# A change to a kernel

A Trainium2 kernel in Tile. Each change is traced through the code before it is run; then its result is given, and at the end why.

## The inputs

From the reference program:

~~~python
D_MODEL = 1024
BATCH = 1
SEQ = 1024
DEPTH = 1
GRID_W = 64
CTX_LEN = 256
N_HEADS = 8
HEAD_DIM = 64
ATTN_W = N_HEADS * HEAD_DIM
WIN_ROWS_MAX = 8
WIN_COLS = 16
FOURIER_GROUPS = 4
FOURIER_GROUP_DIM = 64
FOURIER_W = FOURIER_GROUPS * FOURIER_GROUP_DIM
CONV_W = 256
CONV_K = 31
N_BRANCHES = 3
NORM_EPS = 1e-6
IN_SIZES = (ATTN_W,) * 4 + (FOURIER_W,) * 2 + (CONV_W,) * 3 + (D_MODEL,) * N_BRANCHES
IN_W = sum(IN_SIZES)
kernel_name = 'hybrid_natten_fourier_conformer_prefix_block'
_drawn_inputs = setup_inputs
def setup_inputs(seed: int = 0) -> dict:
    key = jax.random.key(seed)
    ks = jax.random.split(key, 20)
    def nrm(k, shape, s):
        return jax.random.normal(k, shape, jnp.float32) * s
    return {
        'x': nrm(ks[0], (BATCH, SEQ, D_MODEL), 1.0),
        'c': nrm(ks[1], (BATCH, D_MODEL), 1.0),
        'ctx': nrm(ks[2], (BATCH, CTX_LEN, D_MODEL), 1.0),
        'c_ctx': nrm(ks[3], (D_MODEL,), 1.0),
        'w_mod': nrm(ks[4], (DEPTH, D_MODEL, 3 * D_MODEL), 0.5 * D_MODEL ** -0.5),
        'b_mod': nrm(ks[5], (DEPTH, 3 * D_MODEL), 0.01),
        'g_pre': 1.0 + nrm(ks[6], (DEPTH, D_MODEL), 0.02),
        'g_post': 1.0 + nrm(ks[7], (DEPTH, D_MODEL), 0.02),
        'w_in': nrm(ks[8], (DEPTH, D_MODEL, IN_W), D_MODEL ** -0.5),
        'rpb': nrm(ks[9], (DEPTH, N_HEADS, 2 * WIN_ROWS_MAX - 1, 2 * WIN_COLS - 1), 0.5),
        'w_four': nrm(ks[10], (DEPTH, FOURIER_W, FOURIER_W), FOURIER_W ** -0.5),
        'conv_dw': nrm(ks[11], (DEPTH, CONV_K, CONV_W), CONV_K ** -0.5),
        'conv_db': nrm(ks[12], (DEPTH, CONV_W), 0.01),
        'conv_ln_g': 1.0 + nrm(ks[13], (DEPTH, CONV_W), 0.02),
        'conv_ln_b': nrm(ks[14], (DEPTH, CONV_W), 0.01),
        'w_pw': nrm(ks[15], (DEPTH, CONV_W, CONV_W), CONV_W ** -0.5),
        'p_attn': nrm(ks[16], (DEPTH, ATTN_W, D_MODEL), ATTN_W ** -0.5),
        'p_four': nrm(ks[17], (DEPTH, FOURIER_W, D_MODEL), FOURIER_W ** -0.5),
        'p_conv': nrm(ks[18], (DEPTH, CONV_W, D_MODEL), CONV_W ** -0.5),
        'w_out': nrm(ks[19], (DEPTH, D_MODEL, D_MODEL), D_MODEL ** -0.5),
    }
def setup_inputs(seed=0):
    import zlib
    import numpy as np
    out = dict(_drawn_inputs(seed))
    spreads = {}
    factors = {'b_mod': 5.172,
     'g_pre': 6.523,
     'g_post': 25.982,
     'rpb': 5.323,
     'conv_db': 50.985,
     'conv_ln_g': 39.654,
     'conv_ln_b': 64.0}
    for name, (base, spread) in spreads.items():
        noise = np.random.default_rng([zlib.crc32(name.encode()), seed]).standard_normal(out[name].shape)
        drawn = base * np.exp(spread * noise) if base else spread * noise
        out[name] = jnp.asarray(drawn.astype(out[name].dtype))
    for name, factor in factors.items():
        out[name] = (out[name] * factor).astype(out[name].dtype)
    return out
~~~

## The kernel

This version passes the check below. Parts that the changes do not touch are left out, as marked.

~~~python
import math
from contextlib import ExitStack
import numpy as np
import concourse.bass as bass
import concourse.tile as tile
from concourse import mybir
from concourse._compat import with_exitstack
from concourse.masks import make_identity
F32 = mybir.dt.float32
F32R = mybir.dt.float32r
BF16 = mybir.dt.bfloat16
AF = mybir.ActivationFunctionType
ALU = mybir.AluOpType
PSUM = bass.MemoryType.PSUM
DRAM = bass.MemoryType.DRAM
P = 128
D = 1024
T = 1024
TC = 256
KT = D // P
EPS = 1e-6
NEG = -1.0e30
GW = 64
ROWS = T // GW
# ... lines 25 to 32 left out
COL_BSH, COL_BSC, COL_GPRE, COL_C, COL_DB, COL_LG, COL_LB, COL_DW = 0, 8, 16, 24, 32, 34, 36, 38
NCOL = COL_DW + 2 * CONV_K
def dap(ap, offset, dims):
    return bass.AP(tensor=ap.tensor, offset=ap.offset + offset, ap=dims)
# ... lines 37 to 39 left out
def block_kernel(ctx: ExitStack, tc: tile.TileContext, x, ctxt, cvec, cctx, wmodt, wgate,
                 rows2, cols, w_in, rpbp, w_four, w_pw, pst, w_out, masks, bdc, bds, dcos, dsin, out):
    nc = tc.nc
    pe, act, dve, pool, sp = nc.tensor, nc.scalar, nc.vector, nc.gpsimd, nc.sync
    def after(later, earlier):
        tc.add_manual_dep(later.ins, earlier.ins.name,
                          mybir.DependencyInfo(mybir.DependencyClass.NoSync, mybir.DependencyReason.DATA),
                          reason="issue order")
    def pools(stack, **kw):
        return stack.enter_context(tc.tile_pool(reuse_waits="tile", **kw))
    dpool = ctx.enter_context(tc.tile_pool(name="dpool", bufs=1, space=DRAM))
    vd = dpool.tile([T + TC, D], F32, name="vd")
# ... lines 52 to 57 stand in the diff
    hp = pools(hstack, name="hp", bufs=1)
    colt = cst.tile([P, NCOL], F32, name="colt")
    sp.dma_start(colt, cols)
    ident = cst.tile([P, P], F32, name="ident")
    make_identity(nc, ident)
    mhalf = cst.tile([P, 1], F32, name="mhalf")
    pool.memset(mhalf, -0.5)
    ones = cst.tile([P, P], F32, name="ones")
    pool.memset(ones, 1.0)
    hb = cst.tile([P, 4], F32, name="hb")
# ... lines 68 to 73 stand in the diff
    held = []
    state = {"raw": 0, "spl": 0}
    def wreq(ap, k, n, parts=1, lo=None):
        wq.append([ap, k, n, None, None, None, parts, lo])
        return len(wq) - 1
    def emit_raw(i):
        while state["raw"] <= min(i, len(wq) - 1):
            e = wq[state["raw"]]
            t = wp.tile([P, e[1], e[2]], F32, tag="raw", bufs=2, name=f"raw{state['raw']}")
            sp.dma_start(t, e[0])
            e[3] = t
            state["raw"] += 1
    def emit_split(i):
        while state["spl"] <= min(i, len(wq) - 1):
            j = state["spl"]
            emit_raw(j)
            e = wq[j]
# ... lines 91 to 98 stand in the diff
                for op, prev in zip(ops, held):
                    after(op, prev)
            state["spl"] += 1
    def wget(i):
        emit_split(i)
        emit_raw(i + 1)
        emit_split(i + 1)
        emit_raw(i + 2)
        return wq[i][4], wq[i][5]
    def wcol(c0, parts=1):
        return wreq(w_in[:, c0:c0 + P].rearrange("(k p) c -> p k c", p=P), KT, P, parts)
    def mm3(ps, wh, wl, mh, ml, start, stop, **kw):
        pe.matmul(ps, wh, mh, start=start, stop=False, **kw)
        pe.matmul(ps, wh, ml, start=False, stop=False, **kw)
        pe.matmul(ps, wl, mh, start=False, stop=stop, **kw)
    def tokens_half(pm, wh, wl, half):
        ps = pm.tile([P, 512], F32, tag="m", name="ps")
        s = slice(half * 512, half * 512 + 512)
        for k in range(KT):
            mm3(ps, wh[:, k], wl[:, k], hh[k][:, s], hl[k][:, s], k == 0, k == KT - 1)
# ... lines 119 to 122 left out
        ps = None
# ... lines 124 to 127 left out
    def wv(ch, kk):
        return wreq(w_in[kk * 512:(kk + 1) * 512, V0 + ch * 256:V0 + ch * 256 + 256]
                    .rearrange("(k p) c -> p k c", p=P), 4, 256, 2)
    def wdft(m, ch):
        return wreq(m[:, ch * 256:(ch + 1) * 256].rearrange("(k p) c -> p k c", p=P), 4, 256, 2)
    i_s = [[0, 0, 0] for _ in range(8)]
# ... lines 134 to 149 left out
    plan = [["s0", "s1", "q1", "s2"], ["k2", "g0", "q2", "s3"], ["k3", "g1", "q3", "s4"],
            ["g2", "s5", "g3", "s6"]]
    for what in sum(plan, []) + ["s7"]:
        n = int(what[1])
        if what[0] == "k":
            i_k[n] = wcol(K0 + n * P)
        elif what[0] == "q":
            i_q[n] = wcol(Q0 + n * P)
        elif what[0] == "g":
            i_ga[n] = wcol(GA0 + n * P)
        else:
            i_s[n][2] = wcol(SC0 + n * P)
    i_f = [wcol(SF0 + d * P) for d in (4, 5)]
    pairs = []
# ... lines 164 to 173 stand in the diff
    pz = pools(stm, name="pz", bufs=2)
    pst0 = pools(st, name="pst0", bufs=2, space=PSUM)
    ps0 = pools(st, name="ps0", bufs=1, space=PSUM)
    sman = ExitStack()
    sman.enter_context(tc.manual_schedule(engines={
        mybir.EngineType.PE, mybir.EngineType.Activation, mybir.EngineType.DVE, mybir.EngineType.Pool,
        mybir.EngineType.SP}))
    H = (slice(0, 512), slice(512, 1024))
    def wide(tag, name):
        return wp.tile([P, KT, P], F32, tag=tag, name=name).rearrange("p k c -> p (k c)")
    def row_load(src, tag):
        r = wide("wlo", f"sr_{tag}")[0:1]
        sp.dma_start(r, src)
        return r, p0.tile([P, D], F32, name=f"sb_{tag}")
    def row_act(b, h, ps):
        act.activation(b[:, H[h]], ps, AF.Tanh, scale=0.5)
    def row_end(b, h, ps):
        dve.scalar_tensor_tensor(out=b[:, H[h]], in0=b[:, H[h]], scalar=1.0, in1=ps, op0=ALU.add, op1=ALU.mult)
    def row_half(r, b, h):
        ps = pst0.tile([P, 512], F32, tag="tp", name="ps")
        pe.matmul(ps, ones[0:1, :], r[:, H[h]], start=True, stop=True)
# ... lines 195 to 197 left out
    def load_mod(kt):
        wts[kt] = []
        for s in range(2):
            if kt < 5:
                t = pz.tile([P, D], F32, tag="wmod", name="wt", bufs=NB)
            else:
                t = p0.tile([P, D], F32, tag=f"x{2 * (kt - 5) + s}", name="wt")
            sp.dma_start(t, wmodt[s * D + kt * P:s * D + (kt + 1) * P, :])
            wts[kt].append(t)
    def modulation(kt, row, av, sv, which=(0, 1)):
        m = pz.tile([P, 1], F32, tag="mm", name="m")
        for s in which:
            jk = pz.tile([P, D], F32, tag="junk", name="jk", bufs=1)
            dve.tensor_tensor_reduce(out=jk, in0=wts[kt][s], in1=row, scale=0.5,
                                     scalar=colt[:, 8 * s + kt:8 * s + kt + 1],
                                     op0=ALU.mult, op1=ALU.add, accum_out=m if s else sv[:, kt:kt + 1])
        if 1 in which:
            dve.scalar_tensor_tensor(out=av[:, kt:kt + 1], in0=m, scalar=1.0,
                                     in1=colt[:, COL_GPRE + kt:COL_GPRE + kt + 1], op0=ALU.add, op1=ALU.mult)
    def norm_load(src, i, pl):
        xt = pl.tile([P, D], F32, tag=f"x{i}", name=f"x{i}")
        sp.dma_start(xt, src[i * P:(i + 1) * P, :])
        return xt
    def norm_scale(xt, pl, jp, jtag, eng=None):
        jk = jp.tile([P, D], F32, tag=jtag, name="sq", bufs=1)
        ms = pl.tile([P, 1], F32, tag="ms", name="ms", bufs=3)
        if eng is dve:
            dve.tensor_tensor_reduce(out=jk, in0=xt, in1=xt, scale=1.0 / D, scalar=EPS, op0=ALU.mult,
                                     op1=ALU.add, accum_out=ms)
        else:
            ss = pl.tile([P, 1], F32, tag="ss", name="ss", bufs=3)
            act.activation(jk, xt, AF.Square, accum_out=ss)
            dve.tensor_scalar(out=ms, in0=ss, scalar1=1.0 / D, scalar2=EPS, op0=ALU.mult, op1=ALU.add)
        rs = pl.tile([P, 1], F32, tag="rs", name="rs", bufs=3)
        pool.tensor_tensor(out=rs, in0=ms, in1=mhalf, op=ALU.pow)
        return lambda: dve.tensor_scalar(out=xt, in0=xt, scalar1=rs, scalar2=None, op0=ALU.mult)
    av = cst.tile([P, KT], F32, name="av")
    sv = cst.tile([P, KT], F32, name="sv")
    avc = cst.tile([P, KT], F32, name="avc")
    svc = cst.tile([P, KT], F32, name="svc")
    NB, XK = 11, (4, 5, 6)
    w0 = {}
    c_ps = [[ps0.tile([P, 512], F32, name=f"c{c}_{h}") for h in range(2)] for c in range(3)]
    def w0_load(k):
        w0[k] = [pz.tile([P, 384], F32, tag="w0r", name="wr", bufs=3)]
        sp.dma_start(w0[k][0], w_in[k * P:(k + 1) * P, CA0:CA0 + 384])
    def w0_split(k):
        w0[k] += [pz.tile([P, 384], F32R, tag=f"w0{x}", name=f"w0{x}", bufs=3) for x in "hl"]
        split(*w0[k])
    xT = {}
    def turn(k, h):
        tp = pst0.tile([P, 512], F32, tag="tp", name="tp")
        for i in range(4):
            pe.transpose(tp[:, i * P:(i + 1) * P], xts[h * 4 + i][:, k * P:(k + 1) * P], ident)
        if h == 0:
            if k < 6:
                xT[k] = wide(("raw", "whi", "wlo")[k // 2], f"xT{k}")
            elif k == 6:
                xT[k] = p0.tile([P, D], F32, tag="sq", name="xT6", bufs=1)
            else:
                xT[k] = pz.tile([P, D], F32, tag="wmod", name="xT7", bufs=NB)
        act.copy(xT[k][:, H[h]], tp)
    h32s = {}
    def h_mod(k, h, eng):
        t = h32s[k, h] = pz.tile([P, 512], F32, tag="h32", name="h32", bufs=3)
        src = xT[k][:, H[h]]
        if eng is act:
            act.activation(t, src, AF.Identity, scale=av[:, k:k + 1], bias=sv[:, k:k + 1])
        else:
            dve.tensor_scalar(out=t, in0=src, scalar1=av[:, k:k + 1], scalar2=sv[:, k:k + 1],
                              op0=ALU.mult, op1=ALU.add)
    def h_split(k, h, eng=None):
        split(h32s.pop((k, h)), hh[k][:, H[h]], hl[k][:, H[h]], eng)
    def h_part(k, h, eng=None, meng=act):
        h_mod(k, h, meng)
        h_split(k, h, eng)
    def c_part(k, h):
        _, wh, wl = w0[k]
        for lo in range(2):
            for c in range(3):
                cs = slice(c * P, (c + 1) * P)
                if lo:
                    pe.matmul(c_ps[c][h], wh[:, cs], hl[k][:, H[h]], start=False, stop=k == KT - 1)
                else:
                    pe.matmul(c_ps[c][h], wh[:, cs], hh[k][:, H[h]], start=k == 0, stop=False)
                    pe.matmul(c_ps[c][h], wl[:, cs], hh[k][:, H[h]], start=False, stop=False)
    crow, xrow = row_load(cvec, "c"), row_load(cctx, "x")
    xts = [norm_load(x, i, p0) for i in range(4)]
    load_mod(0)
    w0_load(0)
    xts += [norm_load(x, i, p0) for i in range(4, 8)]
# ... lines 289 to 293 left out
    def scales(i, eng=None):
        return norm_scale(xts[i], p0, p0 if eng is None else pz, "sq" if eng is None else "junk", eng)
# ... lines 296 to 298 left out
    for h in range(2):
        pe.matmul(c_ps[1 + h][1], ones[0:1, :], xrow[0][:, H[h]], start=True, stop=True)
# ... lines 301 to 395 left out
        act.activation(th, cb, AF.Tanh, scale=0.5)
# ... lines 397 to 421 left out
        for _ in range(n):
# ... lines 423 to 452 left out
    def gate_tile(wi, pmx, tmp, pre, post):
        wh, wl = wget(wi)
        for h in range(2):
# ... lines 456 to 461 left out
            def gate(th=th, ps=ps, s=s):
# ... lines 463 to 466 left out
    def col_tile(wi, use):
        wh, wl = wget(wi)
# ... lines 469 to 473 left out
    def value_part(ch, wi, tiles):
        wh, wl = wget(i_v[ch][wi])
# ... lines 476 to 493 left out
    def context_keys(p):
        wh, wl = wget(i_kc[p])
        ps = pm.tile([P, 256], F32, tag="m", name="ps")
# ... lines 497 to 502 left out
    def dft_part(ch, i, eo):
        wh, wl = wget(i_dft[ch][i])
        eo.append(pm.tile([P, 2, 256], F32, tag="m", name="eo"))
# ... lines 506 to 512 left out
        for m in range(2):
            pse, pso = eo[0][:, m], eo[1][:, m]
# ... lines 515 to 551 left out
        for _ in range(n):
# ... lines 553 to 570 left out
        act.activation(h32, tp, AF.Identity, scale=avc[:, k:k + 1], bias=svc[:, k:k + 1])
# ... lines 572 to 578 left out
    def half_load(src, shape, tag, bp, b2, rtag=None):
# ... lines 580 to 588 left out
    ef, of, alt = [], [], []
# ... lines 590 to 604 left out
    def fold_alt(c):
# ... lines 606 to 611 left out
        ah, al = bp.tile([P, 2], F32R, name=f"ah{c}"), bp.tile([P, 2], F32R, name=f"al{c}")
# ... lines 613 to 644 left out
        ps = pt_.tile([P, 2], F32, tag="t", name="ps")
# ... lines 646 to 653 left out
    for _ in main:
# ... lines 655 to 686 left out
    def k_tile(p):
        kst = a1.tile([P, 2, T], F32R, tag="kst", name="kst", bufs=2)
        wh, wl = wget(i_k[p])
# ... lines 690 to 695 left out
    def q_tile(p):
        wh, wl = wget(i_q[p])
        for h in range(2):
            qd = a1.tile([P, 2, 2, 4, P], F32R, tag="qd", name="qd", bufs=3)
            for v in tokens_half(pm, wh, wl, h):
# ... lines 701 to 703 left out
                def put(h_, a, b, v=v, qd=qd):
                    src = v[a:a + 64].rearrange("p (r j c) -> p j r c", r=8, j=4)
                    def dst(q0, hl_):
                        return qd[q0:q0 + 64, hl_, h_, :, ::-1].rearrange("p j (r c) -> p j r c", r=8)
                    act.copy(dst(a, 0), src)
                    def low():
                        pool.tensor_copy(dst(b, 0), f32(dst(a, 0)))
                        dve.tensor_tensor(out=dst(a, 1), in0=src, in1=f32(dst(a, 0)), op=ALU.subtract)
                        dve.tensor_tensor(out=dst(b, 1), in0=src, in1=f32(dst(a, 0)), op=ALU.subtract)
                    defer(1, low)
# ... lines 714 to 749 left out
        mean = pt_.tile([P, 512], F32, tag="sw", name="mean")
# ... lines 751 to 758 left out
    for h in range(2):
        adv(4)
        pv_ = psc.tile([P, 4, 2], F32, tag="sc", name="pv_")
        for t in range(4):
            ts_ = slice(t * P, (t + 1) * P)
# ... lines 764 to 789 left out
            ps = psw.tile([P, 512], F32, tag="sw", name="ps")
# ... lines 791 to 795 left out
    for _ in main:
# ... lines 797 to 803 left out
    def s_tile(d):
        wh, wl = wget(i_s[d][2])
# ... lines 806 to 813 left out
    def ga_tile(p):
        if p == 3:
            wh, wl = wget(i_ga[p])
# ... lines 817 to 830 left out
    live = {}
# ... lines 832 to 839 left out
    def scores(p, a, j, h_):
# ... lines 841 to 843 left out
        r0 = 4 * a
        if h_ == 0:
            vt = a2.tile([P, 3, 256], F32R, tag="vt", name="vt", bufs=2)
            for g in range(3):
                sp.dma_start(f32(vt[0:4 * W, g]),
                             dap(vd[0:1, 0:1], ((r0 + 4 * g) * GW + C) * D + p * 256,
                                 [[GW * D, 4], [D, W], [1, 256]]))
# ... lines 851 to 853 left out
        pw_ = psw.tile([P, n], F32, tag="sw", name="pw_")
        mov = kst[:, h_].rearrange("p (r c) -> p r c", c=GW)[:, r0:r0 + 12, C:C + W]
# ... lines 856 to 862 left out
    def exps(p, a, j, h_):
        n = 12 * WJ[j]
        pcs, pw_ = live.pop(("ps", p, a, j, h_))
# ... lines 866 to 869 left out
        dve.tensor_tensor_reduce(out=sb_, in0=pw_, in1=bias.rearrange("p r w -> p (r w)"), scale=1.0,
                                 scalar=mx[:, 0:1], op0=ALU.add, op1=ALU.max, accum_out=mx[:, 1:2])
        nm = a2.tile([P, 1], F32, tag="nm", name="nm", bufs=3)
        dve.tensor_scalar(out=nm, in0=mx[:, 1:2], scalar1=-1.0, scalar2=None, op0=ALU.mult)
        pr = a2.tile([P, n + TC], F32, tag="pr", name="pr", bufs=3)
        sums = a2.tile([P, 2], F32, tag="sums", name="sums", bufs=3)
        act.activation(pr[:, n:n + TC], pcs, AF.Exp, bias=nm, accum_out=sums[:, 1:2])
        act.activation(pr[:, 0:n], sb_, AF.Exp, bias=nm, accum_out=sums[:, 0:1])
        live["pr", p, a, j, h_] = pr, sums
    def norm(p, a, j, h_):
# ... lines 880 to 883 left out
        dve.tensor_scalar(out=pr, in0=pr, scalar1=rc, scalar2=None, op0=ALU.mult)
    def bands(j):
        return ((P, 0, 5),) if WJ[j] == 32 else ((4 * WJ[j], 0, 3), (P, 3, 5))
    def turn(p, a, j, h_):
        n, kw = 12 * WJ[j], 4 * WJ[j]
        pr, _ = live.pop(("pr", p, a, j, h_))
        tp = ppt.tile([P, 8, P], F32, tag="tp", name="tp")
        for b in range(5):
            src = pr[:, b * kw:(b + 1) * kw] if b < 3 else pr[:, n + (b - 3) * P:n + (b - 2) * P]
            pe.transpose(tp[0:(kw if b < 3 else P), b], src, ident)
# ... lines 894 to 897 left out
    def turn_lo(p, a, j, h_):
        pt, tp = live["pt", p, a, j, h_]
        for q, b0, b1 in bands(j):
            dve.tensor_tensor(out=pt[0:q, b0:b1, 1], in0=tp[0:q, b0:b1], in1=f32(pt[0:q, b0:b1, 0]),
                              op=ALU.subtract)
    def weighted(p, a, j, h_):
        vc = kv[p][2]
        kw = 4 * WJ[j]
        vt, (pt, _) = live["vt", p, a, j], live.pop(("pt", p, a, j, h_))
# ... lines 907 to 919 left out
    def join(p, a, j, h_):
        s_, t_ = live["t"]
        o = live.pop(("o", p, a, j, h_))
# ... lines 923 to 926 left out
        dst = attn[p].rearrange("p (r c) -> p r c", c=GW)[:, 8 * a:8 * a + 8, 16 * j:16 * j + 16]
        pool.tensor_tensor(out=dst, in0=t_[:, 0:P][:, ::-1].rearrange("p (r c) -> p r c", c=16),
                           in1=t_[:, P:2 * P][:, ::-1].rearrange("p (r c) -> p r c", c=16), op=ALU.add)
    cman = ExitStack()
# ... lines 931 to 939 left out
    for i in range(NU + 4):
        n = i % 16
        if n == 0:
            for _ in cur:
                pass
            if i < NU:
                cur, left = fill_pair(i // 16), 8 * len(plan[i // 16])
                if i > 0:
                    attn.append(aop.tile([P, T], F32, tag="attn", name=f"attn{i // 16}", bufs=2))
# ... lines 949 to 967 left out
        for _ in range(share):
            next(cur, None)
        at(3, weighted)
    now[0] = None
    for h in range(2):
        s = slice(h * 512, h * 512 + 512)
        pool.tensor_tensor(out=attn[3][:, s], in0=attn[3][:, s], in1=th3[h], op=ALU.mult)
    sp.dma_start(fcd[3], attn[3])
    cman.close()
    ats.close()
    fx.close()
# ... lines 979 to 989 stand in the diff
        return gp.tile([P, T], F32R, tag=f"g{i}", name=name)
    tsum = {n: [slot(4 * i + j, f"t{n}{j}") for j in range(4)] for i, n in enumerate((2, 3, 4))}
    bop = {(1, 1): [(hh[k][:, H[0]], hl[k][:, H[0]]) for k in range(4)],
           (2, 1): [(hh[4 + k][:, H[0]], hl[4 + k][:, H[0]]) for k in range(4)],
           (2, 2): [(hh[4 + k][:, H[1]], hl[4 + k][:, H[1]]) for k in range(4)],
           1: [(hh[k][:, H[1]], hl[k][:, H[1]]) for k in range(4)]}
    for n in (2, 3, 4):
        bop[n] = [(tsum[n][k // 2][:, H[k % 2]], tsum[n][2 + k // 2][:, H[k % 2]]) for k in range(4)]
    MG = (6, 5, 4, 3, 2, 7, 1, 0)
    ts = {}
    def parts(k):
        return [[f32(v) for v in bop[i][k]] for i in ((1, 1), 1, (2, 1), (2, 2))]
    def h_sums(k):
        (b11, l11), (b12, l12), _, (b22, l22) = parts(k)
        for n in (1, 2, 3, 0):
            i = 4 * k + (n - 1) % 4
            ts[n, k] = mg[MG[i // 2]][:, H[i % 2]]
        t0, t1, t2, t3 = (ts[n, k] for n in range(4))
        dve.tensor_tensor(out=t0, in0=b12, in1=l12, op=ALU.add)
        pool.tensor_tensor(out=t2, in0=b22, in1=l22, op=ALU.add)
        dve.tensor_tensor(out=t1, in0=t0, in1=b11, op=ALU.subtract)
        dve.tensor_tensor(out=t1, in0=t1, in1=l11, op=ALU.subtract)
        pool.tensor_tensor(out=t3, in0=t2, in1=t0, op=ALU.subtract)
        dve.tensor_tensor(out=t2, in0=t2, in1=t1, op=ALU.subtract)
    def h_last(k):
        b21, l21 = parts(k)[2]
        t2 = ts[4, k] = ts[2, k]
        pool.tensor_tensor(out=t2, in0=b21, in1=t2, op=ALU.subtract)
        pool.tensor_tensor(out=t2, in0=t2, in1=l21, op=ALU.add)
    def h_split(n, *ks):
# ... lines 1020 to 1025 stand in the diff
        dst = [v[:, 4 * j:4 * j + 4] for v in hl_]
# ... lines 1027 to 1036 stand in the diff
        put(n, "a12", a12, c0, 1)
    def wsum(n, i):
# ... lines 1039 to 1046 stand in the diff
        put(n, "s1", ops[n, 0], c1, 0)
        put(n, "s2", ops[n, 1], c1, 1)
    def prep_c(n):
        c2 = wtile(f"c2{n}")
# ... lines 1051 to 1068 stand in the diff
            dve.tensor_copy(t, ps)
        return t
    def emit_th(row, h, src):
        th = d2.tile([P, 512], F32, tag="th", name="th", bufs=2)
# ... lines 1073 to 1078 stand in the diff
            act.activation(mg[d + i][:, s], src, AF.Tanh, scale=0.5)
        elif kind == "s":
            emit_th(thd[d + i], h, src)
        else:
            th = d2.tile([P, 512], F32, tag="th", name="th", bufs=2)
            act.activation(th, src, AF.Tanh, scale=0.5)
# ... lines 1085 to 1092 stand in the diff
    def step(n, what):
# ... lines 1094 to 1119 stand in the diff
    allman = ExitStack()
    allman.enter_context(tc.manual_schedule(engines={
        mybir.EngineType.PE, mybir.EngineType.Activation, mybir.EngineType.DVE, mybir.EngineType.Pool,
        mybir.EngineType.SP}))
    def reg(i, h):
        emit_th(thd[12 + i], h, run(tokens_half(pm, *wf[i], h)))
    state["lo"] = dve
    wf = [wget(w) for w in i_f]
    del state["lo"]
    h_sums(0)
# ... lines 1130 to 1142 left out
    prep_a(0)
# ... lines 1144 to 1146 left out
    wsum(0, 0)
    wsum(0, 1)
    reg(1, 0)
    prep_b(0)
    wsum(0, 2)
    wsum(0, 3)
    prep_c(0)
# ... lines 1154 to 1156 left out
    order = [0, 1, 2, 3, 4, 5, 6, 7, 12, 13, 15, 14, 8, 9, 10, 11]
    gh, gl = [], []
    def stack_load():
        for k in range(8):
            for t, s in zip((hh, hl), H):
                sp.dma_start(f32(t[k][:, H[0]]), fcd[k][:, s])
    def stack_in(*ks):
        for k in ks:
            gh.append(slot(order[2 * k], f"gh{k}"))
            gl.append(slot(order[2 * k + 1], f"gl{k}"))
# ... lines 1167 to 1173 stand in the diff
    prep_d(0)
    go(0, "p1")
    h_split(3, 2, 3)
    go(0, "p2", "p5")
    h_split(4, 0, 1)
    go(0, "p6")
    prep_a(1)
    h_split(4, 2, 3)
    wsum(1, 0)
    wsum(1, 1)
    for r in range(4, 8):
        sp.dma_start(mg[r], fcd[r])
    go(0, "p3")
    go(1, "p1")
    prep_b(1)
    wsum(1, 2)
    wsum(1, 3)
    go(0, "p7", "g7")
    go(1, "p2")
    prep_c(1)
    go(0, "p4")
    prep_d(1)
    for n in range(1, NP):
        more = n + 1 < NP
        if n > 1:
            go(n, "p1", "p2")
        if not more:
            stack_load()
        go(n, "p6")
        if more:
            prep_a(n + 1)
            wsum(n + 1, 0)
            wsum(n + 1, 1)
        else:
            stack_in(0, 1)
            state["lo"] = dve
            emit_split(i_p[0])
        go(n, "p5")
        go(n, "p7")
        if more:
            go(n, "g7")
            prep_b(n + 1)
            wsum(n + 1, 2)
            wsum(n + 1, 3)
        else:
            stack_in(2, 3)
            go(n, "g7")
        go(n, "p3")
        if more:
            prep_c(n + 1)
        else:
            stack_in(4)
        go(n, "p4")
# ... lines 1227 to 1235 stand in the diff
            for b in (1, 2):
                th[b, h] = tmp("th") if b == 1 else d2.tile([P, 512], F32, tag="sw", name="th", bufs=4)
                sp.dma_start(th[b, h], thd[d + 8 * (b == 1)][:, H[h]])
        for h in range(2):
            s = H[h]
            th[0, h] = mg[d][:, s]
            for b, (k0, k1) in enumerate(((0, 4), (4, 6), (6, 8))):
                ps = bank("ps")
                for k in range(k0, k1):
                    mm3(ps, wh[:, k], wl[:, k], gh[k][:, s], gl[k][:, s], k == k0, k == k1 - 1)
# ... lines 1246 to 1336 stand in the diff
    m = np.full((P, 6, 384), NEG, np.float32)
    for a in range(2):
        for jt, (j, W, C) in enumerate(((0, 24, 0), (1, 32, 8), (3, 24, 40))):
            v = m[:, a * 3 + jt, :12 * W].reshape(8, 16, 12, W)
            for r in range(8):
                rs = min(max(8 * a + r - 4, 0), ROWS - 8) - 4 * a
                for c in range(16):
                    cs = min(max(16 * j + c - 8, 0), GW - 16) - C
                    v[7 - r, 15 - c, rs:rs + 8, cs:cs + 16] = 0.0
    return m
def _constants():
# ... lines 1348 to 1352 left out
    for i in range(2):
        s = slice(64 * i, 64 * i + 64)
        bc[s, s], bs[s, s] = np.cos(pd) / 256.0, np.sin(pd) / 256.0
    return [a.astype(np.float32) for a in (bc, bs, np.cos(ph), np.sin(ph))]
def kernel(**inputs):
# ... lines 1358 to 1360 left out
    def col(v, n):
        return v.reshape(n, P).T
# ... lines 1363 to 1367 left out
    arrays = {
        "x": g["x"][0], "ctx": g["ctx"][0], "c": g["c"], "c_ctx": g["c_ctx"][None],
        "wmodt": wm[:, :2 * D].T, "wgate": wm[:, 2 * D:],
        "rows2": np.stack([bm[2 * D:], g["g_post"][0]])[None],
        "cols": np.concatenate([col(bm[:D], 8), col(bm[D:2 * D], 8), col(g["g_pre"][0], 8), col(g["c"][0], 8),
                                col(g["conv_db"][0], 2), col(g["conv_ln_g"][0], 2), col(g["conv_ln_b"][0], 2),
                                dw[:, :P].T, dw[:, P:].T], axis=1),
        "w_in": g["w_in"][0], "rpbp": rpbp, "w_four": g["w_four"][0], "w_pw": g["w_pw"][0],
        "pst": np.concatenate([g["p_attn"][0], g["p_four"][0], g["p_conv"][0]]),
        "w_out": g["w_out"][0], "masks": _masks(), "bdc": bc, "bds": bs, "dcos": dc, "dsin": dsn,
# ... lines 1378 to 1380 left out
    for name, a in arrays.items():
        a = np.ascontiguousarray(a)
        feed[f"in_{name}_dram"] = a
        aps.append(nc.dram_tensor(f"in_{name}_dram", a.shape, mybir.dt.from_np(a.dtype), kind="ExternalInput").ap())
    o = nc.dram_tensor("out_0_dram", (T, D), F32, kind="ExternalOutput").ap()
# ... lines 1386 to 1388 left out
    return r.results[0]["out_0_dram"].reshape(1, T, D)
~~~

## The check

Each version is built for the chip and then run in the instruction-level simulator with its race detector on. The run must end, and the outputs must be finite and agree with the reference within bounds. A version can fail by a data race, a semaphore race, a deadlock, NaN or inf, wrong values, a read of memory that it has not written, or a refusal by the build. The simulator fills memory that was never written with NaN and refuses most reads of bytes that still belong to an earlier tile. Tile gives a tile its slot at its first write; tiles of one tag take their slots in the order in which the code first writes them, while other ready work may be reordered; a deadlock over slots is found when the kernel is built. The race detector takes semaphore waits and drains, with what follows from them, as order. Queue order serves between TensorE's matmuls and transposes, except in the row-tile case below; on another engine it does not order a compute instruction's write after an earlier compute instruction's read, whatever the distance. It also counts as data races, when nothing orders them, two engines on one PSUM bank and 32-partition quadrant, reads included; two matmuls from different row tiles of one tiling mode into one bank and quadrant; and two Pool instructions in which different Q7 cores both read or both write the same 16 partitions, the cores being counted from each operand's start partition. A wait on an engine's compute instruction covers its earlier compute instructions. Most reads of SBUF or PSUM bytes last written under another tensor's name are refused, padding included.

## Change 1, to the kernel above

~~~diff
--- before.py
+++ after.py
@@ -52,6 +52,7 @@
     fcd = dpool.tile([8, P, T], F32, name="fcd")
     thd = dpool.tile([16, P, T], F32, name="thd")
     rsd = dpool.tile([1, T], F32, name="rsd")
+    wsd = dpool.tile([8, P, 1024], F32, name="wsd")
     cst = ctx.enter_context(tc.tile_pool(name="cst", bufs=1))
     wp = ctx.enter_context(tc.tile_pool(name="wp", bufs=2))
     hstack = ctx.enter_context(ExitStack())
@@ -68,6 +69,7 @@
     dve.tensor_scalar(out=hb, in0=colt[:, COL_LG:COL_LG + 4], scalar1=0.5, scalar2=None, op0=ALU.mult)
     hh = [hp.tile([P, T], F32R, tag=f"hh{k}", name=f"hh{k}") for k in range(KT)]
     hl = [hp.tile([P, T], F32R, tag=f"hl{k}", name=f"hl{k}") for k in range(KT)]
+    WB = (0, 2, 4, 5, 6, 3, 7)
     def split(src, hi, lo, lo_eng=None):
         return act.copy(hi, src), (lo_eng or pool).tensor_tensor(out=lo, in0=src, in1=f32(hi), op=ALU.subtract)
     wq = []
@@ -91,8 +93,11 @@
             if e[6] == 0:
                 state["spl"] += 1
                 continue
-            e[4] = wp.tile([P, e[1], e[2]], F32R, tag="whi", name=f"whi{j}")
-            e[5] = wp.tile([P, e[1], e[2]], F32R, tag="wlo", name=f"wlo{j}")
+            if len(e) > 8:
+                e[4], e[5] = e[8]()
+            else:
+                e[4] = wp.tile([P, e[1], e[2]], F32R, tag="whi", name=f"whi{j}")
+                e[5] = wp.tile([P, e[1], e[2]], F32R, tag="wlo", name=f"wlo{j}")
             for i in range(e[6]):
                 ks = slice(i * e[1] // e[6], (i + 1) * e[1] // e[6])
                 ops = split(e[3][:, ks], e[4][:, ks], e[5][:, ks], e[7] or state.get("lo"))
@@ -164,10 +169,20 @@
     for kind, d, c0 in ([("s", 14, SF0 + 6 * P), ("g", 6, GC0), ("g", 4, GF0)]
                         + [("a", d, SA0 + d * P) for d in range(0, 8, 2)]):
         pairs.append((kind, d, [wcol(c0 + i * P, 0) for i in range(2)]))
+    i_w = []
+    def wblock(i):
+        b, j = WB[i // 2], i % 2
+        ap = (w_out[(b // 2) * 512 + j * 256:(b // 2) * 512 + j * 256 + 256, (b % 2) * 512:(b % 2) * 512 + 512]
+              .rearrange("(k p) c -> p k c", p=P) if b < 4 else
+              wsd[2 * (b - 4) + j].rearrange("p (k c) -> p k c", k=2))
+        i_w.append(wreq(ap, 2, 512))
+        wq[-1].append(lambda: wdst(i))
     for d in range(8):
         i_p[d] = wreq(pst[:, d * P:(d + 1) * P].rearrange("(k p) c -> p k c", p=P), KT, P)
-    i_o1 = [wreq(w_out[kk * 256:(kk + 1) * 256, 0:512].rearrange("(k p) c -> p k c", p=P), 2, 512)
-            for kk in range(4)]
+        for _ in range(2 if d in (4, 5, 6) else 0):
+            wblock(len(i_w))
+    for i in range(6, 14):
+        wblock(i)
     st = ExitStack()
     stm = ExitStack()
     p0 = pools(stm, name="p0", bufs=1)
@@ -979,11 +994,13 @@
     ao_stack.close()
     ms_ = ExitStack()
     mp = pools(ms_, name="mp", bufs=1, side="right")
-    mg = [mp.tile([P, T], F32, name=f"mg{d}") for d in range(8)]
+    mgt = [mp.tile([P, 4, T], F32, name=f"mg{i}") for i in range(2)]
+    mg = [mgt[d // 4][:, d % 4] for d in range(8)]
     ds = ExitStack()
     gp = pools(ds, name="gp", bufs=1)
-    d2 = pools(ds, name="d2", bufs=5)
     pm = pools(ds, name="pmd", bufs=8, space=PSUM)
+    d2s = ExitStack()
+    d2 = pools(d2s, name="d2", bufs=5)
     def tmp(name):
         return d2.tile([P, 512], F32, tag="tmp", name=name)
     def slot(i, name):
@@ -1020,6 +1037,7 @@
         for k in ks:
             split(ts[n, k], *bop[n][k], pool if n == 4 else dve)
     ops = {}
+    NP = len(pairs)
     def wtile(nm):
         return [wp.tile([P, KT, P], F32R, tag=t, name=nm) for t in ("whi", "wlo")]
     def put(n, name, src, hl_, j):
@@ -1027,10 +1045,15 @@
         split(src, *dst, dve)
         ops[n, name] = dst
     def blocks(n):
+        if n >= NP:
+            c0, c1 = ((n - NP + 4 * i) * P for i in range(2))
+            return (mgt[0][:, :, c0:c0 + P], mgt[1][:, :, c0:c0 + P],
+                    mgt[0][:, :, c1:c1 + P], mgt[1][:, :, c1:c1 + P])
         r0, r1 = (wq[i][3] for i in pairs[n][2])
         return r0[:, 0:4], r0[:, 4:8], r1[:, 0:4], r1[:, 4:8]
     def prep_a(n):
-        emit_raw(pairs[n][2][1])
+        if n < NP:
+            emit_raw(pairs[n][2][1])
         a11, a12, _, _ = blocks(n)
         c0 = wtile(f"c0{n}")
         put(n, "a11", a11, c0, 0)
@@ -1039,8 +1062,9 @@
         a11, a12, a21, a22 = blocks(n)
         i0, i1, op = ((a21, a22, ALU.add), (ops.get((n, 0)), a11, ALU.subtract), (a11, a21, ALU.subtract),
                       (a12, ops.get((n, 1)), ALU.subtract))[i]
-        t = d2.tile([P, 512], F32, tag="sw", name=f"w{i}", bufs=4).rearrange("p (k c) -> p k c", k=4)
-        (pool if n else dve).tensor_tensor(out=t, in0=i0, in1=i1, op=op)
+        t = (d2 if n < NP else d3).tile([P, 512], F32, tag="sw", name=f"w{i}", bufs=4 if n < NP else 3)
+        t = t.rearrange("p (k c) -> p k c", k=4)
+        (pool if n % NP else dve).tensor_tensor(out=t, in0=i0, in1=i1, op=op)
         ops[n, i] = t
     def prep_b(n):
         c1 = [slot(12 + i, f"c1{n}").rearrange("p (k c) -> p k c", k=8) for i in range(2)]
@@ -1051,18 +1075,20 @@
         put(n, "s3", ops[n, 2], c2, 0)
         put(n, "s4", ops[n, 3], c2, 1)
     def prep_d(n):
-        c3 = slot(14, f"c3{n}").rearrange("p (k c) -> p k c", k=8)
+        c3 = (slot(14, f"c3{n}") if n < NP else hp.tile([P, T], F32R, tag="hl7", name=f"c3{n}"))
+        c3 = c3.rearrange("p (k c) -> p k c", k=8)
         c3 = c3[:, 0:4], c3[:, 4:8]
         put(n, "a22", blocks(n)[3], c3, 0)
-        emit_raw(pairs[n][2][1] + 2)
+        if n < NP:
+            emit_raw(pairs[n][2][1] + 2)
     def product(ps, n, a, b, start):
         ah, al = ops[n, a]
         for k in range(4):
-            mm3(ps, ah[:, k], al[:, k], *bop[b][k], start and k == 0, k == 3, skip_group_check=True)
+            mm3(ps, ah[:, k], al[:, k], *(bop if n < NP else wop)[b][k], start and k == 0, k == 3, skip_group_check=True)
     def bank(name):
         return pm.tile([P, 512], F32, tag="m", name=name)
-    def snap(ps, eng, name):
-        t = tmp(name)
+    def snap(n, ps, eng, name):
+        t = tmp(name) if n < NP else d3.tile([P, 512], F32, tag="tmp", name=name, bufs=3)
         if eng is act:
             act.copy(t, ps)
         else:
@@ -1073,6 +1099,9 @@
         act.activation(th, src, AF.Tanh, scale=0.5)
         sp.dma_start(row[:, H[h]], th)
     def emit_gate(n, i, h, src):
+        if n >= NP:
+            emit_out(n, i, h, src)
+            return
         kind, d, _ = pairs[n]
         s = H[h]
         if kind == "a":
@@ -1085,8 +1114,8 @@
             dve.scalar_tensor_tensor(out=th, in0=th, scalar=1.0, in1=src, op0=ALU.add, op1=ALU.mult)
             pool.tensor_tensor(out=mg[d + i][:, s], in0=mg[d + i][:, s], in1=th, op=ALU.mult)
             sp.dma_start(fcd[d + i][:, s], mg[d + i][:, s])
-    def add(eng, a, b, name):
-        t = tmp(name)
+    def add(n, eng, a, b, name):
+        t = tmp(name) if n < NP else d3.tile([P, 512], F32, tag="c", name=name, bufs=4)
         eng.tensor_tensor(out=t, in0=a, in1=b, op=ALU.add)
         return t
     px = {}
@@ -1094,26 +1123,26 @@
         if what == "p1":
             px[n, "x"] = bank("x")
             product(px[n, "x"], n, "a11", (1, 1), True)
-            px[n, "s1"] = snap(px[n, "x"], act, "s1")
+            px[n, "s1"] = snap(n, px[n, "x"], act, "s1")
         elif what == "p2":
             y = bank("y")
             product(y, n, "a12", (2, 1), True)
-            emit_gate(n, 0, 0, add(dve, px[n, "s1"], y, "c11"))
+            emit_gate(n, 0, 0, add(n, dve, px[n, "s1"], y, "c11"))
         elif what == "p5":
             px[n, "z"] = bank("z")
             product(px[n, "z"], n, "s1", 1, True)
-            px[n, "s5"] = snap(px[n, "z"], act, "s5")
+            px[n, "s5"] = snap(n, px[n, "z"], act, "s5")
         elif what == "p6":
             product(px[n, "x"], n, "s2", 2, False)
-            px[n, "s2"] = snap(px[n, "x"], dve, "u2")
+            px[n, "s2"] = snap(n, px[n, "x"], dve, "u2")
         elif what == "p7":
             product(px[n, "x"], n, "s3", 3, False)
-            px[n, "u3"] = snap(px[n, "x"], dve, "u3")
+            px[n, "u3"] = snap(n, px[n, "x"], dve, "u3")
         elif what == "g7":
-            emit_gate(n, 1, 1, add(pool, px[n, "u3"], px[n, "s5"], "c22"))
+            emit_gate(n, 1, 1, add(n, pool, px[n, "u3"], px[n, "s5"], "c22"))
         elif what == "p3":
             product(px[n, "z"], n, "s4", (2, 2), False)
-            emit_gate(n, 0, 1, add(dve, px[n, "s2"], px[n, "z"], "c12"))
+            emit_gate(n, 0, 1, add(n, dve, px[n, "s2"], px[n, "z"], "c12"))
         elif what == "p4":
             product(px[n, "x"], n, "a22", 4, False)
             emit_gate(n, 1, 0, px[n, "x"])
@@ -1167,7 +1196,6 @@
         for t, s in zip((hh, hl), H):
             for k in ks:
                 split(f32(t[k][:, H[0]]), gh[k][:, s], gl[k][:, s], dve)
-    NP = len(pairs)
     def go(n, *what):
         for w in what:
             step(n, w)
@@ -1227,9 +1255,63 @@
         if more:
             prep_d(n + 1)
     stack_in(5, 6, 7)
-    mh = [hp.tile([P, T], F32R, tag=f"hh{k}", name=f"mh{k}") for k in range(KT)]
-    ml = [hp.tile([P, T], F32R, tag=f"hl{k}", name=f"ml{k}") for k in range(KT)]
-    def project(d):
+    hslot = [f"h{c}{k}" for k in range(KT) for c in "hl"]
+    def hw(i, name):
+        return hp.tile([P, T], F32, tag=hslot[i], name=name)
+    wr = {}
+    def load_blocks():
+        for b in range(4):
+            for j in range(2):
+                wr[b, j] = hw(2 * b + j, f"wr{b}{j}")
+                r0 = (b // 2) * 512 + j * 256
+                sp.dma_start(wr[b, j].rearrange("p (k c) -> p k c", k=2),
+                             w_out[r0:r0 + 256, (b % 2) * 512:(b % 2) * 512 + 512].rearrange("(k p) c -> p k c", p=P))
+    def wt(n, j, eng):
+        i0, i1 = ((1, 0), (3, 4), (3, 1), (2, 5))[n]
+        wr[4 + n, j] = hw(8 + 2 * n + j if n < 2 else (2 + j if n == 2 else 12 + j), f"wt{n}{j}") \
+            if n != 2 else wr[1, j]
+        eng.tensor_tensor(out=wr[4 + n, j], in0=wr[i0, j], in1=wr[i1, j], op=ALU.subtract)
+    def wstore(n):
+        for j in range(2):
+            sp.dma_start(wsd[2 * n + j], wr[4 + n, j])
+    def wdst(i):
+        tags = (hslot[2 * i:2 * i + 2] if i < 7 else None)
+        if tags:
+            v = [hp.tile([P, T], F32R, tag=t, name=f"wo{i}") for t in tags]
+        else:
+            v = [slot((0, 1, 2, 3, 4, 5, 6, 7, 8, 9, 10, 11, 14, 15)[2 * (i - 7) + c], f"wo{i}") for c in range(2)]
+        v = [t.rearrange("p (k c) -> p k c", k=2) for t in v]
+        wop.setdefault(WK[i // 2], []).extend((v[0][:, k], v[1][:, k]) for k in range(2))
+        return v
+    wop = {}
+    WK = ((1, 1), (2, 1), 1, 2, 3, (2, 2), 4)
+    csil = cst.tile([P, KT], F32, name="csil")
+    cth = cst.tile([P, KT], F32, name="cth")
+    gacc = hw(14, "gacc")
+    gate = {}
+    def gate_rows(k):
+        if k == 0:
+            act.activation(cth, colt[:, COL_C:COL_C + KT], AF.Tanh, scale=0.5)
+            dve.scalar_tensor_tensor(out=csil, in0=cth, scalar=1.0, in1=colt[:, COL_C:COL_C + KT],
+                                     op0=ALU.add, op1=ALU.mult)
+        gw = hw(15, "gw")
+        sp.dma_start(gw, wgate[k * P:(k + 1) * P, :])
+        if k == 0:
+            dve.tensor_scalar(out=gacc, in0=gw, scalar1=csil[:, 0:1], scalar2=None, op0=ALU.mult)
+        else:
+            dve.scalar_tensor_tensor(out=gacc, in0=gw, scalar=csil[:, k:k + 1], in1=gacc, op0=ALU.mult, op1=ALU.add)
+    def gate_end():
+        grow = [hw(i, "grow") for i in (12, 13)]
+        for i, t in enumerate(grow):
+            sp.dma_start(t, dap(rows2, i * D, [[0, P], [1, D]]))
+        ggb = gate["ggb"] = hw(15, "ggb")
+        for s in H:
+            ps = bank("ps")
+            pe.matmul(ps, ones, gacc[:, s], start=True, stop=True)
+            dve.scalar_tensor_tensor(out=ggb[:, s], in0=ps, scalar=0.5, in1=grow[0][:, s], op0=ALU.mult, op1=ALU.add)
+            dve.tensor_tensor(out=ggb[:, s], in0=ggb[:, s], in1=grow[1][:, s], op=ALU.mult)
+    load_blocks()
+    def project(d, extra):
         wh, wl = wget(i_p[d])
         th = {}
         for h in range(2):
@@ -1246,91 +1328,130 @@
                 t = th[b, h]
                 dve.scalar_tensor_tensor(out=t, in0=t, scalar=1.0, in1=ps, op0=ALU.add, op1=ALU.mult)
                 if b > 0:
-                    pool.tensor_tensor(out=mg[d][:, s], in0=mg[d][:, s], in1=t, op=ALU.add)
-            done.append((d, s))
-            if len(done) > 1:
-                split_merged()
-    def split_merged():
-        d, s = done.pop(0)
-        split(mg[d][:, s], mh[d][:, s], ml[d][:, s], dve)
-    done = []
+                    (dve if d == 7 and h == 1 else pool).tensor_tensor(out=mg[d][:, s], in0=mg[d][:, s], in1=t, op=ALU.add)
+            extra(h)
+    def side(d, h):
+        if d < 4:
+            gate_rows(2 * d + h)
+        if d == 1:
+            wt(0, h, dve)
+        elif d == 2:
+            wt(1, h, dve)
+            wt(2, h, pool)
+            if h:
+                wstore(0)
+        elif d == 3:
+            wt(3, h, dve)
+            if h:
+                wstore(1)
+                wstore(2)
+        elif d == 4 and h == 0:
+            wstore(3)
+            gate_end()
+        if d in (4, 5, 6) and h:
+            emit_split(i_w[2 * (d - 4) + 1])
+        if d == 7 and h == 0:
+            emit_split(i_w[6])
+            c0 = wtile("c0o")
+            put(NP, "a11", mgt[0][:, :, 0:P], c0, 0)
+            ops["c0"] = c0
     for d in range(8):
-        project(d)
-    split_merged()
+        project(d, lambda h: side(d, h))
+    d2s.close()
+    d3 = pools(ds, name="d3", bufs=4)
+    ssum = cst.tile([P, 16], F32, name="ssum")
+    yrow = {}
+    xts = {}
+    def x_load(n):
+        for i in range(2):
+            t = xts[n, i] = wp.tile([P, D], F32, tag="raw", name="xt", bufs=2)
+            r = (n - NP + 4 * i) * P
+            sp.dma_start(t, x[r:r + P, :])
+    def emit_out(n, i, h, src):
+        t = n - NP + 4 * i
+        ggb = gate["ggb"]
+        sq = d3.tile([P, 512], mybir.dt.bfloat16, tag="sq", name="sq", bufs=1)
+        act.activation(sq, src, AF.Square, accum_out=ssum[:, 2 * t + h:2 * t + h + 1])
+        if (i, h) == (1, 0):
+            y = d3.tile([P, 512], F32, tag="c", name="y")
+            dve.tensor_tensor(out=y, in0=src, in1=ggb[:, H[h]], op=ALU.mult)
+        else:
+            y = src
+            pool.tensor_tensor(out=y, in0=y, in1=ggb[:, H[h]], op=ALU.mult)
+        yrow[t, h] = y
+        if (t, 1 - h) not in yrow:
+            return
+        v = d3.tile([P, 1], F32, tag="v", name="v", bufs=2)
+        dve.tensor_tensor(out=v, in0=ssum[:, 2 * t:2 * t + 1], in1=ssum[:, 2 * t + 1:2 * t + 2], op=ALU.add)
+        dve.tensor_scalar(out=v, in0=v, scalar1=1.0 / D, scalar2=16.0 * EPS, op0=ALU.mult, op1=ALU.add)
+        rs = d3.tile([P, 1], F32, tag="rs", name="rs", bufs=2)
+        pool.tensor_tensor(out=rs, in0=v, in1=mhalf, op=ALU.pow)
+        xt = xts[n, i]
+        for hh_ in (1 - h, h):
+            s = H[hh_]
+            dve.scalar_tensor_tensor(out=xt[:, s], in0=yrow[t, hh_], scalar=rs, in1=xt[:, s], op0=ALU.mult, op1=ALU.add)
+            sp.dma_start(out[t * P:(t + 1) * P, s], xt[:, s])
+    n = NP
+    a12 = mgt[1][:, :, 0:P]
+    dst = [v[:, 4:8] for v in ops["c0"]]
+    for ks in (slice(0, 3), slice(3, 4)):
+        split(a12[:, ks], *(v[:, ks] for v in dst), dve)
+    ops[n, "a12"] = dst
+    wsum(n, 0)
+    wsum(n, 1)
+    go(n, "p1")
+    prep_b(n)
+    emit_split(i_w[7])
+    go(n, "p2")
+    wsum(n, 2)
+    wsum(n, 3)
+    emit_split(i_w[8])
+    go(n, "p5")
+    prep_c(n)
+    emit_split(i_w[9])
+    emit_split(i_w[10])
+    go(n, "p6")
+    emit_split(i_w[11])
+    prep_d(n)
+    go(n, "p7")
+    emit_split(i_w[12])
+    emit_split(i_w[13])
+    x_load(n)
+    go(n, "g7")
+    prep_a(n + 1)
+    wsum(n + 1, 0)
+    wsum(n + 1, 1)
+    go(n, "p3")
+    prep_b(n + 1)
+    wsum(n + 1, 2)
+    wsum(n + 1, 3)
+    prep_c(n + 1)
+    go(n, "p4")
+    prep_d(n + 1)
+    for n in range(NP + 1, NP + 4):
+        more = n + 1 < NP + 4
+        x_load(n)
+        go(n, "p1", "p2")
+        go(n, "p6")
+        if more:
+            prep_a(n + 1)
+            wsum(n + 1, 0)
+            wsum(n + 1, 1)
+        go(n, "p5")
+        go(n, "p7")
+        go(n, "g7")
+        if more:
+            prep_b(n + 1)
+            wsum(n + 1, 2)
+            wsum(n + 1, 3)
+        go(n, "p3")
+        if more:
+            prep_c(n + 1)
+        go(n, "p4")
+        if more:
+            prep_d(n + 1)
     allman.close()
     ds.close()
-    fs = ExitStack()
-    op = pools(fs, name="op", bufs=1)
-    o2 = pools(fs, name="o2", bufs=2)
-    pso = pools(fs, name="pso", bufs=1, space=PSUM)
-    p1 = [pso.tile([P, 512], F32, name=f"po{t}") for t in range(8)]
-    woh = op.tile([P, KT, 512], F32R, name="woh")
-    wol = op.tile([P, KT, 512], F32R, name="wol")
-    for k in range(KT):
-        wh, wl = wget(i_o1[k // 2])
-        for t in range(8):
-            ts_ = slice(t * P, (t + 1) * P)
-            mm3(p1[t], mh[k][:, ts_], ml[k][:, ts_], wh[:, k % 2], wl[:, k % 2], k == 0, k == KT - 1)
-        r = o2.tile([P, 512], F32, tag="wor", name="r")
-        sp.dma_start(r, w_out[k * P:(k + 1) * P, 512:1024])
-        split(r, woh[:, k], wol[:, k], dve)
-    csil = cst.tile([P, KT], F32, name="csil")
-    cth = cst.tile([P, KT], F32, name="cth")
-    act.activation(cth, colt[:, COL_C:COL_C + KT], AF.Tanh, scale=0.5)
-    dve.scalar_tensor_tensor(out=csil, in0=cth, scalar=1.0, in1=colt[:, COL_C:COL_C + KT], op0=ALU.add, op1=ALU.mult)
-    gacc = op.tile([P, D], F32, name="gacc")
-    for k in range(KT):
-        gw = o2.tile([P, D], F32, tag="xo", name="gw")
-        sp.dma_start(gw, wgate[k * P:(k + 1) * P, :])
-        if k == 0:
-            dve.tensor_scalar(out=gacc, in0=gw, scalar1=csil[:, 0:1], scalar2=None, op0=ALU.mult)
-        else:
-            dve.scalar_tensor_tensor(out=gacc, in0=gw, scalar=csil[:, k:k + 1], in1=gacc, op0=ALU.mult, op1=ALU.add)
-    grow = []
-    for i in range(2):
-        t = o2.tile([P, D], F32, tag="xo", name="grow")
-        sp.dma_start(t, dap(rows2, i * D, [[0, P], [1, D]]))
-        grow.append(t)
-    ggb = op.tile([P, D], F32, name="ggb")
-    ys, s1 = [], []
-    for t in range(8):
-        y = op.tile([P, 512], F32, name=f"y{t}")
-        dve.tensor_copy(y, p1[t])
-        sq = o2.tile([P, 512], F32, tag="osq", name="sq")
-        ss = o2.tile([P, 2], F32, name=f"ss{t}", bufs=1)
-        act.activation(sq, y, AF.Square, accum_out=ss[:, 0:1])
-        ys.append(y)
-        s1.append(ss)
-    for h in range(2):
-        s = slice(h * 512, h * 512 + 512)
-        ps = pso.tile([P, 512], F32, name=f"po{6 + h}")
-        pe.matmul(ps, ones, gacc[:, s], start=True, stop=True)
-        dve.scalar_tensor_tensor(out=ggb[:, s], in0=ps, scalar=0.5, in1=grow[0][:, s], op0=ALU.mult, op1=ALU.add)
-        pool.tensor_tensor(out=ggb[:, s], in0=ggb[:, s], in1=grow[1][:, s], op=ALU.mult)
-    for t in range(8):
-        pool.tensor_tensor(out=ys[t], in0=ys[t], in1=ggb[:, 0:512], op=ALU.mult)
-    for t in range(8):
-        ts_ = slice(t * P, (t + 1) * P)
-        xt = o2.tile([P, D], F32, tag="xo", name="xt")
-        sp.dma_start(xt, x[ts_, :])
-        ps = pso.tile([P, 512], F32, name=f"po{t}")
-        for k in range(KT):
-            mm3(ps, mh[k][:, ts_], ml[k][:, ts_], woh[:, k], wol[:, k], k == 0, k == KT - 1)
-        sq = o2.tile([P, 512], F32, tag="osq", name="sq")
-        act.activation(sq, ps, AF.Square, accum_out=s1[t][:, 1:2])
-        v = o2.tile([P, 1], F32, tag="ov", name="v")
-        dve.tensor_tensor(out=v, in0=s1[t][:, 0:1], in1=s1[t][:, 1:2], op=ALU.add)
-        dve.tensor_scalar(out=v, in0=v, scalar1=1.0 / D, scalar2=16.0 * EPS, op0=ALU.mult, op1=ALU.add)
-        rs = o2.tile([P, 1], F32, tag="or", name="rs")
-        pool.tensor_tensor(out=rs, in0=v, in1=mhalf, op=ALU.pow)
-        yg = o2.tile([P, 512], F32, tag="yg", name="yg")
-        dve.tensor_tensor(out=yg, in0=ps, in1=ggb[:, 512:], op=ALU.mult)
-        o = o2.tile([P, D], F32, tag="oo", name="o")
-        for h, src in ((0, ys[t]), (1, yg)):
-            s = slice(h * 512, h * 512 + 512)
-            dve.scalar_tensor_tensor(out=o[:, s], in0=src, scalar=rs, in1=xt[:, s], op0=ALU.mult, op1=ALU.add)
-            sp.dma_start(out[ts_, s], o[:, s])
-    fs.close()
     ms_.close()
     hstack.close()
 def _masks():
~~~

### Trace

Step 1. Hunks in order.
- `wsd`: a new DRAM tile of 8 blocks [128,1024]. `WB` is the block order.
- `emit_split`: an entry with a ninth element gets its destinations from `e[8]()`.
- `wblock`: 14 weight requests interleaved after `i_p[4..6]`, the last eight after `i_p[7]`; `i_o1` is gone.
- `mg` becomes slices of two [P,4,T] tiles, and `d2` moves to its own stack `d2s` opened after `pm`.
- `blocks`, `prep_*`, `wsum`, `product`, `snap`, `add` and `emit_gate` get branches for n >= NP, using `d3`, `wop` and, in `prep_d`, `hp` tag "hl7".
- `mh`/`ml` are gone; `hslot`, `hw`, `load_blocks`, `wt`, `wstore`, `wdst`, `gate_rows`, `gate_end` and `side` reuse the 16 `hp` tags.
- The tail is replaced by Winograd passes n = NP..NP+3, with `emit_out` writing the output.

Step 2. Request entries. `wreq` appends a list of 8 fields; `wq[-1].append(lambda: wdst(i))` adds field 8, and `len(e) > 8` selects it. Does the lambda capture a changing `i`? `i` is the parameter of `wblock`, one binding per call, so each lambda keeps its own number.

Step 3. Which block goes under which key? `WB = (0, 2, 4, 5, 6, 3, 7)` against `WK = ((1, 1), (2, 1), 1, 2, 3, (2, 2), 4)`: B11, B21, T1, T2, T3, B22, T4. `wt` with n=0 gives B12-B11, n=1 gives B22-T1, n=2 gives B22-B12, n=3 gives B21-T2. The old `h_sums`/`h_last` give b12-b11, b22-t1, b22-b12 and b21-t2 under keys 1 to 4. The pairing agrees. Each `wdst` pair j=0,1 extends two k entries, so four per key, as `product` needs.

Step 4. The `hp` tags. `hslot = [f"h{c}{k}" for k in range(KT) for c in "hl"]` has k outside, so index 2k is "hh k" and 2k+1 is "hl k": 0 is hh0, 1 is hl0, 12 is hh6, 13 is hl6, 14 is hh7, 15 is hl7. `hp` has `bufs=1`, so one live tile per tag.
- `wr[b,j]`, b<4: indices 0..7.
- `wt` n=0: 8,9; n=1: 10,11; n=2 in place on `wr[1,j]`; n=3: 12,13.
- `gacc`: 14. `gw`: 15, eight times. `grow`: 12,13. `ggb`: 15.
- `wdst(0..6)`: pairs 0,1 up to 12,13; `wdst(7..13)` go to `gp` slots.

Step 5. Does `wdst` overwrite a live source? First trip, i=0: split by `wget(i_p[4])`, which also does `emit_split(i + 1)`; it takes 0,1, holding `wr[0,*]`, last read by `wt(0)` at d=1. i=1 takes 2,3: T3 in place, stored by `wstore(2)` at d=3. i=2 takes 4,5, read last by `wt(3)` at d=3. i=6 takes 12,13 at d=7, where `grow` was last read in `gate_end` at d=4. All those reads are traced earlier and Tile's waits order them. Is `wsd` read before it is written? Requests 4 and up read it, after request i_p[6] in the queue; all four `wstore` calls are traced by d=4, h=0. All eight rows are written, 2n+j for n=0..3.

Step 6. Operands of the new tail. Pool in `emit_out` works on `y = src`, an SBUF "c" tile, except for (i,h) = (1,0), where `src` is the PSUM bank `px[n,"x"]` and DVE does the product into an SBUF tile. GpSimd never meets PSUM, which the Trainium skill's PSUM page forbids it. DVE's `add` takes one PSUM and one SBUF tensor, at most one from PSUM. The bf16 `sq` goes to SBUF. The "c" tag with 4 buffers takes c11, c22, c12 and y per trip, four in all.

Step 7. Life of `ggb`. `ggb = gate["ggb"] = hw(15, "ggb")` is written in `gate_end` at d=4, after the last `gw` read. Its readers after `gate_end` are every `in1=ggb[:, H[h]]` in `emit_out`, from n=NP up to NP+3.

Step 8. Is "hl7" asked for in between? `prep_d`: `c3 = (slot(14, f"c3{n}") if n < NP else hp.tile([P, T], F32R, tag="hl7", name=f"c3{n}"))`. The tail calls `prep_d(n)` with n=NP straight after `go(n, "p6")`. Tag hl7 has one buffer and `ggb` holds it. Was `ggb` perhaps at index 14, leaving hl7 free? Step 4's order settles that: 14 is hh7, where `gacc` lies, dead after `gate_end`; 15 is hl7, where `ggb` lies.

Step 9. What does the slot wait for? `c3` gets its slot at its first write, the `act.copy` of `put(n, "a22", ...)`, which must wait for the release of `ggb`, after all its accessors. Accessors traced later include `emit_out` from g7, p3 and p4 of NP, and those of NP+1..NP+3. Can they run without `c3`? p4 of NP does `product(px[n, "x"], n, "a22", 4, False)`, whose weights are `ops[n,"a22"]`, that is `c3`; then `emit_gate(n, 1, 0, px[n, "x"])` has DVE multiply that bank by `ggb`. So c3's write waits on the release, the release on that multiply, the multiply on the product, the product on c3's write.

Step 10. Could reordering break the ring? The ring is data and slot, not priority; besides, `allman` schedules all five engines manually in code order, so ACT's copy also stands before the later Square activations. A single trip already closes it. The next `prep_d(NP+1)` repeats the request for hl7 while NP+2's reads of `ggb` are outstanding.

Step 11. Remaining places. `prep_b(NP)` takes `gp` slots 12 and 13, held by gh/gl until project(7) has read them, and `wdst(7)` to `wdst(13)` take 0..11, 14 and 15 after it; no overlap. `d2s.close()` before `d3` follows stack order, since `d2` was opened last. `x_load` uses the "raw" tag with two buffers, both tiles of a trip ending with their output DMAs; the last raw requests were split before. The inner lines of `slot`'s neighbours left out carry no weight here.

Step 12. Weighing. The block algebra, request order and `wsd` traffic trace clean. The one fault is `c3` for n >= NP on tag "hl7" while `ggb` lives there in a one-buffer pool, with c3's own product needed for a later read of `ggb`. It holds on every schedule, and slot deadlocks are found when the kernel is built, before any value is computed. The forecast is a deadlock at the build.

Verdict before the run: it deadlocks (chance of passing: 4 in 100).

### Result

The version deadlocked.

~~~text
DeadlockException: Deadlock detected!
Tile c37_8971 (needed by I-8972, InstTensorCopy from kernel.py::74) is waiting for a slot of tag 'hl7' of pool 'hp' (bufs=1); all of that tag's slots are held by ggb_8537.
Tile xt_9000 (needed by I-9001, InstDMACopy from kernel.py::1369) is waiting for a slot of tag 'raw' of pool 'wp' (bufs=2); all of that tag's slots are held by raw75_8988, raw76_8994.
If the tiles on a line above must be live at the same time, raise bufs= for their tag or give some of them another tag.
  line 1507, in kernel: with tile.TileContext(nc) as tc:
~~~

## Trying a fix

Steps 8 and 9 found it: c37_8971 is trip NP = 7's `c3`, refused 'hl7' by ggb_8537. The raw75/raw76 line follows, their splits queueing behind I-8972. The repair needs a tag free throughout the tail; 'hh7' is, once `gate_end` has read `gacc`.

~~~diff
--- before.py
+++ after.py
@@ -1076,5 +1076,5 @@
         put(n, "s4", ops[n, 3], c2, 1)
     def prep_d(n):
-        c3 = (slot(14, f"c3{n}") if n < NP else hp.tile([P, T], F32R, tag="hl7", name=f"c3{n}"))
+        c3 = (slot(14, f"c3{n}") if n < NP else hp.tile([P, T], F32R, tag="hh7", name=f"c3{n}"))
         c3 = c3.rearrange("p (k c) -> p k c", k=8)
         c3 = c3[:, 0:4], c3[:, 4:8]
~~~

`wdst` stops at hh6 and hl6, so only `gacc` precedes `c3` on hh7, and each later `c3` is traced after the p4 that last reads its predecessor. The tile has the same size, so no space is added. The raw tag then drains before `x_load`. The risk is a fault in the never-simulated tail: a race, or a slot ring among the d3 tags; a recount of their buffers finds none. Chance of passing: 85 in 100.

The patched version passed the check.

The run confirms that the slot ring is gone and that the raw line needed no mend of its own; it says nothing of a chip, on which the patched version was not run. The patch cures the fault for the check and gives up no part of the change. Exchanging indices 14 and 15 among `gacc`, `gw` and `ggb` would also serve. "only `gacc` precedes `c3` on hh7" is false: `hh[7]` held that tag first.

## Why change 1 failed

The rule is the check's, and the message names the two tiles: a tile waits at its first write until its tag has a free slot, and with one buffer a slot whose holder has a use that needs the waiting tile's data never comes free. Before the change the lines were safe: `c3` always took `slot(14, ...)` of `gp`, and `ggb` had its own tile in the pool `op`, opened after `ds.close()`.

On a chip. The build stops while the instructions are being ordered, so no program exists and nothing reaches a chip.

The trace in hindsight. The forecast was right, by the cause reported; steps 8 and 9 decided it.

Step 5 is false in "Requests 4 and up read it": requests 10 and 11 have `WB[5]` = 3 and read `w_out`; 4 to 9, 12 and 13 read `wsd`.

Step 8 is false in "straight after `go(n, "p6")`": `emit_split(i_w[11])` stands between.

Step 1 is false in "`prep_*`": only `prep_a` and `prep_d` get a branch for n >= NP, while `prep_b` and `prep_c` are unchanged.

None of these touches the verdict. The failed build left two things open: step 11's account of the "raw" tag, since the message has `xt_9000` waiting there, and the block algebra with the `wsd` traffic, since no value was computed. The patched version changes neither and passed, which bears both out for the check. Step 11 set unseen lines aside without resting on them.

To carry over. When freed one-buffer tags are reused through an index table, translate each index to its tag and list every later request for that tag by literal name. Check that no tile still holding the tag has a use that must come after the newcomer's first write, directly or through other instructions.
